# A change to a kernel

A Trainium2 kernel in Tile. Each change is traced through the code before it is run; then its result is given, and at the end why.

## The inputs

From the reference program:

~~~python
D_MODEL = 1024
BATCH = 1
SEQ = 512
DEPTH = 2
DEC_BATCH = 1
DEC_SEQ = 512
PAST_LEN = 128
N_MIXERS = 2
N_FGROUPS = 8
F_GROUP = D_MODEL // N_FGROUPS
HEAD_DIM = 128
N_HEADS = D_MODEL // HEAD_DIM
N_KV_HEADS = 2
KV_GROUP = N_HEADS // N_KV_HEADS
QKV_DIM = (N_HEADS + 2 * N_KV_HEADS) * HEAD_DIM
AXIS_DIM = HEAD_DIM // 2
ROPE_THETA = 10000.0
GRID_W = 64
Q_BLOCK = 128
D_FF = 4 * D_MODEL
EPS = 1e-6
kernel_name = "fourier_gqa_axial_hybrid_encoder"
_drawn_inputs = setup_inputs
def setup_inputs(seed: int = 0) -> dict:
    key = jax.random.key(seed)
    ks = jax.random.split(key, 16)
    n_a = (DEPTH + N_MIXERS - 1) // N_MIXERS
    n_b = DEPTH // N_MIXERS
    f32 = jnp.float32
    def w(k, shape, fan_in):
        return jax.random.normal(k, shape, f32) * (fan_in ** -0.5)
    def gain(k, shape):
        return 1.0 + 0.02 * jax.random.normal(k, shape, f32)
    return {
        "x_prompt": jax.random.normal(ks[0], (BATCH, SEQ, D_MODEL), f32),
        "x_sample": jax.random.normal(ks[1], (DEC_BATCH, DEC_SEQ, D_MODEL), f32),
        "fourier_norm": gain(ks[2], (n_a, D_MODEL)),
        "fourier_w_out": w(ks[3], (n_a, D_MODEL, D_MODEL), D_MODEL),
        "attn_norm": gain(ks[4], (n_b, D_MODEL)),
        "attn_w_qkv": w(ks[5], (n_b, D_MODEL, QKV_DIM), D_MODEL),
        "attn_q_norm": gain(ks[6], (n_b, HEAD_DIM)),
        "attn_k_norm": gain(ks[7], (n_b, HEAD_DIM)),
        "attn_w_o": w(ks[8], (n_b, N_HEADS * HEAD_DIM, D_MODEL), N_HEADS * HEAD_DIM),
        "mlp_norm": gain(ks[9], (DEPTH, D_MODEL)),
        "mlp_w_up": w(ks[10], (DEPTH, D_MODEL, D_FF), D_MODEL),
        "mlp_w_down": w(ks[11], (DEPTH, D_FF, D_MODEL), D_FF),
        "final_norm": gain(ks[12], (D_MODEL,)),
    }
def setup_inputs(seed=0):
    import zlib
    import numpy as np
    out = dict(_drawn_inputs(seed))
    spreads = {}
    factors = {'fourier_norm': 4.252,
     'attn_norm': 8.0,
     'attn_q_norm': 8.0,
     'attn_k_norm': 8.0,
     'final_norm': 2.895}
    for name, (base, spread) in spreads.items():
        noise = np.random.default_rng([zlib.crc32(name.encode()), seed]).standard_normal(out[name].shape)
        drawn = base * np.exp(spread * noise) if base else spread * noise
        out[name] = __import__('jax').numpy.asarray(drawn.astype(out[name].dtype))
    for name, factor in factors.items():
        out[name] = (out[name] * factor).astype(out[name].dtype)
    return out
~~~

## The kernel

This version passes the check below. Parts that the changes do not touch are left out, as marked.

~~~python
import math
from itertools import chain
from contextlib import nullcontext
import numpy as np
import concourse.bass as bass
import concourse.tile as tile
from concourse import mybir
from concourse._compat import with_exitstack
from concourse.masks import make_identity
F32 = mybir.dt.float32
F32R = mybir.dt.float32r
BF16 = mybir.dt.bfloat16
AF = mybir.ActivationFunctionType
ALU = mybir.AluOpType
AX = mybir.AxisListType
P = 128
D = 1024
S = 512
NSEQ = 2
NT = S // P
KC = D // P
# ... lines 22 to 25 left out
HD = 128
EPS = 1e-6
# ... lines 28 to 37 left out
def trunk_kernel(ctx, tc, x_in, xt_in, y_out, tables, rope, gfour, gcol, grow, gfin,
# ... lines 39 to 41 left out
    cons = ctx.enter_context(tc.tile_pool(name="cons", bufs=1))
# ... lines 43 to 46 left out
    sm = ctx.enter_context(tc.tile_pool(name="sm", bufs=24))
# ... lines 48 to 50 left out
    def nm(s):
        n_[0] += 1
        return f"{s}_{n_[0]}"
    def slot(shape, dt):
        return act.tile(shape, dt, tag="u4", name=nm("u"))
    def tm(shape=(P, 512), dt=F32):
        return tmp.tile(list(shape), dt, tag="t2", name=nm("t"))
    def small(n=4):
        return sm.tile([P, n], F32, tag="s", name=nm("s"), padded_shape=[P, 8])
    def ps():
        return psp.tile([P, 512], F32, tag="ps", name=nm("ps"))
    def f32(ap):
        return ap.bitcast(F32)
    def mm3(out, lh, ll, rh, rl, first, last):
        nc.tensor.matmul(out, lh, rh, start=first, stop=False)
        nc.tensor.matmul(out, lh, rl, start=False, stop=False)
        nc.tensor.matmul(out, ll, rh, start=False, stop=last)
    def split(dst_hi, dst_lo, src, eng=nc.vector):
        hi = nc.scalar.copy(dst_hi, src)
        return hi, eng.tensor_sub(dst_lo, src, f32(dst_hi))
# ... lines 71 to 75 left out
        nc.scalar.activation(dst_hi, src, AF.Copy, scale=scale)
        nc.vector.scalar_tensor_tensor(dst_lo, src, scale, f32(dst_hi), ALU.mult, ALU.subtract)
    def load_raw(src, shape=(P, 1024)):
# ... lines 79 to 87 left out
    def halves(raw, n=512, home=own, done=lambda x: None):
        hi, lo = home()
        done(split(hi[:, : 2 * n], lo[:, : 2 * n], raw)[1])
        return [(hi[:, i * n : (i + 1) * n], lo[:, i * n : (i + 1) * n]) for i in range(2)]
    def lent():
        return slot([P, 1024], F32R), slot([P, 1024], F32R)
    def load_w(src, eng=nc.vector, parts=1, home=own):
        raw = load_raw(src)
        w = home()
        for i in range(parts):
            sl = slice(i * 1024 // parts, (i + 1) * 1024 // parts)
# ... lines 99 to 103 left out
    def rsqrt(out, ss, n, inv, room=None):
        for step in rsqrt_steps(out, ss, n, inv, room=room):
            step()
    def rsqrt_steps(out, ss, n, inv, more=EPS, room=None):
        v, r = small(n)[:, :n], small(n)[:, :n]
        s, t = (small(n)[:, :n], small(n)[:, :n]) if room is None else (room[:, :n], room[:, n : 2 * n])
        return [
            lambda: nc.vector.tensor_scalar(v, ss, inv, more, ALU.mult, ALU.add),
            lambda: nc.scalar.activation(s, ss, AF.Sqrt, scale=inv, bias=eps[:, :1] if more is EPS else more),
            lambda: nc.vector.reciprocal(r, s),
            lambda: nc.vector.tensor_mul(t, r, r) if room is None else nc.scalar.activation(t, r, AF.Square),
            lambda: nc.vector.scalar_tensor_tensor(t, t, -0.5, v, ALU.mult, ALU.mult),
            lambda: nc.vector.scalar_tensor_tensor(out, t, 1.5, r, ALU.add, ALU.mult),
        ]
# ... lines 118 to 127 left out
    xs, acc, apart = {}, {}, {}
# ... lines 129 to 134 left out
    def square(q, fo, n=512, alone=False, first=0):
# ... lines 136 to 144 left out
    def sums(q, n=NT):
        o = ps()
        parts = [acc[q]] + ([apart.pop(q)] if q in apart else [])
# ... lines 148 to 165 left out
    class Blocks:
        def __init__(self, g0):
            self.g0, self.f, self.r, self.rows, self.b = g0, {}, {}, {}, {}
        def gain(self, q, fo):
            if (q, fo // 2) not in self.f:
                self.f[q, fo // 2] = slot([P, 2, 512], F32)
            nc.scalar.activation(self.f[q, fo // 2][:, fo % 2], xt(q, fo), AF.Copy,
                                 scale=gc[:, self.g0 + fo : self.g0 + fo + 1])
        def root(self, q):
            self.r[q] = small()
            ss, room = sums(q)
            rsqrt(self.r[q][:, :NT], ss, NT, 1.0 / D, room)
        def spread(self, q):
            self.rows[q] = spread(self.r[q])
        def norm(self, q, i):
# ... lines 181 to 186 left out
        def first(self, i):
# ... lines 188 to 220 left out
        def second_sums(self):
            f, t1, t2 = self.f, [], []
            for c in range(2):
                self.norm(1, c)
                yield
                self.norm(1, 2 + c)
# ... lines 227 to 247 left out
    xa = {}
    def load_x(q, t, queue=nc.sync):
        xa[q, t] = slot([P, D], F32)
        queue.dma_start(xa[q, t], x_in[q][t * P : (t + 1) * P, :])
    tabs, exact, nyqs = {}, [], []
    def put_nyq():
        nyqs.append(slot([P, 512], F32R))
# ... lines 255 to 261 stand in the diff
        exact.append(t)
    def w_pair(src, n, a):
        b = slot([P, D], F32)
        nc.sync.dma_start(a[:n], src[0])
        nc.sync.dma_start(b[:n], src[1])
        return a, b
    def begin():
        gr, g = slot([P, D], F32), cons.tile([P, KC], F32, name="g")
        nc.sync.dma_start(g, gfour)
# ... lines 271 to 280 stand in the diff
        for i in range(2):
            o = ps()
            for k in range(4):
                c = 4 * i + k
                nc.tensor.transpose(o[:, k * P : (k + 1) * P], g[:, c : c + 1].broadcast_to([P, P]), ident)
            halves.append(o)
        return gr, halves
    one = small(1)
# ... lines 289 to 299 left out
    nc.vector.memset(f32(filler), 1.0)
    def cosT(c):
        return tabs[2 * c][:, :516].rearrange("p (a b) -> p a b", a=2)
    def sinT():
        return tabs[1].rearrange("p (a b) -> p a b", a=2)
# ... lines 305 to 325 stand in the diff
        def plus_there(self, i):
            self.p[i] = self.xg[i][:, :512]
            nc.gpsimd.dma_start(self.p[i], self.xg[i][:, 512:], accum_op=ALU.add)
        def minus(self, i):
            self.m[i] = tm()
            nc.vector.tensor_sub(self.m[i], self.xg[i][:, :512], self.xg[i][:, 512:])
        def chain(self, a, b):
            for step in self.steps[a:b]:
                step()
            if b == 6 and self.c == 0 and self.q:
                self.rm = small(1)
                nc.gpsimd.tensor_mul(self.rm[:, :1], self.r[:, 1:2], mask)
# ... lines 338 to 355 stand in the diff
                return
            n = sm.tile([P, 2, 64], F32R, tag="ny", name=nm("ny"), bufs=2)
            nc.gpsimd.memset(f32(n), 0.0)
            n32 = sm.tile([P, 16], F32, tag="n32", name=nm("n32"), bufs=2)
            twice = n.rearrange("p i (r w c) -> p i w r c", r=2, w=4)
            rr = r[:, 1:2]
            if self.c == 0:
                rr, w = self.rm[:, :1], 16
                nc.vector.tensor_scalar(n32[:, 8:16], m2[:, 0:512:64], r[:, 1:2], None, ALU.mult)
            stt(n32[:, 0:8], m2[:, 0:512:64], rr, m1[:, 0:512:64], ALU.mult, ALU.add)
            stt(p1, p2, rr, p1, ALU.mult, ALU.add)
            stt(m2, m2, r[:, 1:2], m1, ALU.mult, ALU.subtract)
            src = n32[:, :w].rearrange("p (w c) -> p w c", c=8).unsqueeze(2).broadcast_to([P, w // 8, 2, 8])
            split(twice[:, 0, : w // 8], twice[:, 1, : w // 8], src)
            ny[self.q, self.c] = n
        def split_hi(self):
            h = [slot([P, 2, 512], F32R) for _ in range(2)]
            ee[self.q, self.c], oo[self.q, self.c] = h
            for x, y in zip(h, (self.p[0], self.m[1])):
                nc.scalar.copy(x[:, 0], y)
        def split_lo(self):
            for x, y in ((ee, self.p[0]), (oo, self.m[1])):
                x = x[self.q, self.c]
                nc.vector.tensor_sub(x[:, 1], y, f32(x[:, 0]))
        def split_even(self):
            e = slot([P, 2, 512], F32R)
            split(e[:, 0], e[:, 1], self.p[0])
            ee[self.q, self.c] = e
        def split_odd(self):
            o = slot([P, 2, 512], F32R)
            if self.c == 0:
                nc.scalar.activation(self.m[1][0:1, :], self.p[1][0:1, :], AF.Copy, scale=self.r[0:1, 1:2])
            split(o[:, 0], o[:, 1], self.m[1])
            oo[self.q, self.c] = o
        def split(self):
            self.split_even()
            self.split_odd()
    def seq_even(o, lhs, alt, c):
        if c == 1:
            nc.tensor.matmul(o, alt[0], tabs[0][:, 516:774], start=False, stop=False)
            nc.tensor.matmul(o, alt[1], tabs[0][:, 516:774], start=False, stop=False)
        mm3(o, lhs[0], lhs[1], cosT(c)[:, 0], cosT(c)[:, 1], c == 0, c == 1)
    def exact_even(k, j, o):
        nc.tensor.matmul(o[:, :258], parts[k][0][:, j * P : (j + 1) * P], cosX[k], start=k == 0, stop=k == 2)
# ... lines 400 to 406 stand in the diff
    def seq_part(q, j, c, o, v):
        js = slice(j * P, (j + 1) * P)
        seq_even(o[:, :258], [ee[q, c][:, i, js] for i in range(2)],
                 [oo[q, 0][:, i, js] for i in range(2)], c)
        cs = slice(c * 256, (c + 1) * 256)
        mm3(v[:, :256], oo[q, c][:, 0, js], oo[q, c][:, 1, js],
            sinT()[:, 0, cs], sinT()[:, 1, cs], c == 0, c == 1)
    def seq_evac(q, o, v):
        if q == 0:
            t = slot([P, 514], F32)
            nc.scalar.copy(t[:, :258], o[:, :258])
            nc.scalar.copy(t[:, 258:], v[:, :256])
            return t[:, :258], t[:, 258:]
        a, b = slot([P, 2, 258], F32R), tm((P, 2, 256), F32R)
        split(a[:, 0], a[:, 1], o[:, :258])
# ... lines 422 to 516 stand in the diff
            self.j = j
# ... lines 518 to 539 stand in the diff
            self.h = slot([P, 4, 64], F32R)
            nc.sync.dma_start(f32(self.h[:, 2:]), w_nyq)
            h, ab = self.h, f32(self.h[:, 2:])
            nc.gpsimd.tensor_sub(ab[:, 0], ab[:, 0], ab[:, 1])
# ... lines 544 to 551 stand in the diff
            return w[:, fo * P : (fo + 1) * P]
        for k in range(4):
            u = uv[q, k][:, :, c0 : c0 + n]
            for i, fo in enumerate(fos):
                mm3(o[i], lhs(ws[k][0], fo), lhs(ws[k][1], fo), u[:, 0], u[:, 1], k == 0,
                    k == 3 and extra is None)
        if extra is not None:
            for i, fo in enumerate(fos):
# ... lines 560 to 566 stand in the diff
        x = xt(q, fo)
        nc.vector.tensor_add(x[:, :257], o[:, :257], x[:, :257])
        nc.vector.tensor_add(x[:, 257:], o[:, 1:256], x[:, 257:])
    def odd_add(q, fo, o):
        x = xt(q, fo)
        nc.vector.tensor_add(x[:, 1:256], o[:, 1:256], x[:, 1:256])
        nc.vector.tensor_sub(x[:, 257:], x[:, 257:], o[:, 1:256])
    def odd_put(q, fo, o):
        x = xt(q, fo)
        nc.scalar.copy(x[:, 1:256], o[:, 1:256])
        nc.scalar.activation(x[:, 257:], o[:, 1:256], AF.Copy, scale=-1.0)
    def even_put(q, fo, o):
        x = xt(q, fo)
        both = x.rearrange("p (h n) -> p h n", h=2)
        nc.vector.tensor_add(both[:, :, 1:], o[:, 1:256].unsqueeze(1).broadcast_to([P, 2, 255]), both[:, :, 1:])
        nc.scalar.copy(x[:, 0:257:256], o[:, 0:257:256])
    def add_input(q, i):
        nc.gpsimd.dma_start(xs[q, i], xt_in[q][i], accum_op=ALU.add)
    ET = mybir.EngineType
# ... lines 586 to 710 stand in the diff
        blocks = Blocks(0)
        def hook1(at, j):
            if at == "seq":
                if j < 3:
                    square(0, j)
            else:
# ... lines 717 to 723 stand in the diff
            if fo < 4:
                for i in range(2 * fo, 2 * fo + 2):
                    blocks.gain(0, i)
                if fo != 2:
                    put_away(0, fo)
            if fo == 2:
                blocks.root(0)
            if fo == 3:
                blocks.spread(0)
            if 3 < fo:
                blocks.first(fo - 4)
# ... lines 735 to 737 left out
        def gain1(fo):
            blocks.gain(1, fo)
            if fo % 2:
                put_away(1, fo // 2)
        for fo in range(KC):
# ... lines 743 to 756 left out
        for fo in range(KC - 2, KC):
            gain1(fo)
    def project(q, fo, ws, parts, n=512):
        o, fs, x = ps(), slice(fo * P, (fo + 1) * P), xt(q, fo)
        for k in range(len(parts)):
            w, a = ws[k], parts[k]
            mm3(o[:, :n], w[0][:, fs], w[1][:, fs], a[0][:, :n], a[1][:, :n], k == 0, k == len(parts) - 1)
        nc.vector.tensor_add(x[:, :n], o[:, :n], x[:, :n])
    spill = [{op: [drm.tile([n, P, 512], F32, name=f"spill_{l}_{op}_{g}") for g, (_, n) in enumerate(GROUPS[l])]
              for op in ROW + SUM} for l in range(2)]
    plain = [drm.tile([P, 2, 512], F32, name=f"plain_{f}") for f in range(2 * PLAIN)]
    def product(o, w, h, first=True):
        n = len(h)
        for k in range(n):
            sl = slice(k * P, (k + 1) * P)
            for i, (x, y) in enumerate(((0, 0), (0, 1), (1, 0))):
                nc.tensor.matmul(o, w[x][:, sl], h[k][y], start=first and k + i == 0,
                                 stop=k == n - 1 and i == 2, skip_group_check=not first)
    wo_added = []
    def first_product(l, blocks, rows, ahead):
# ... lines 777 to 781 left out
        def squares(t, src):
            nc.scalar.activation(t, src, AF.Relu)
            nc.scalar.activation(t, t, AF.Square)
        class Pair:
# ... lines 786 to 791 left out
            def first(self):
# ... lines 793 to 908 left out
        for _ in todo:
# ... lines 910 to 937 left out
    def second_product(l, blocks, rows, late=lambda: None, ready=lambda m: None):
        e, new = [], [True] * 4
        there, owed = set(), []
        def fetch(op, g, n):
            h = []
            for k in range(0, n, 2):
                hi, lo = slot([P, 2, 512], F32R), slot([P, 2, 512], F32R)
                nc.sync.dma_start(f32(lo), spill[l][op][g][k : k + 2].rearrange("n p f -> p n f"))
                h.append((hi, lo))
            return h
# ... lines 948 to 951 left out
        def add(x, o):
# ... lines 953 to 976 left out
        class Row:
# ... lines 978 to 982 left out
            def split(self):
                self.w = rows_early.pop(self.m, None) or halves(self.raw, self.n * P, (own, narrow)[self.n == 2])
            def first(self):
# ... lines 986 to 993 left out
        class Sums:
# ... lines 995 to 1008 left out
            def split_4(self):
                hi, lo = (own, narrow)[self.n == 2]()
# ... lines 1011 to 1015 left out
            def go(self, i):
                m, x0, x1 = self.m, xs[0, self.m], xs[1, self.m]
# ... lines 1018 to 1020 left out
                first = bank not in self.o
# ... lines 1022 to 1028 left out
        steps = [(16 * g + 4 * m if i else 16 * g - 8 + 4 * m if g else m - 4, i, m, g, n)
# ... lines 1030 to 1076 left out
        for _, i, m, g, n in sorted(steps):
# ... lines 1078 to 1106 left out
        def hook():
            for x in later:
                x[0] += 1
            if later and later[0][0] > 2:
                _, op, g, h = later.pop(0)
                b.pop(op, None)
                puts.extend(put(op, h))
                held[op] = g
# ... lines 1115 to 1168 left out
    def token_scale(q):
        r = sm.tile([P, NT], F32, tag="rs", name=nm("rs"), bufs=2)
        ss, room = sums(q)
# ... lines 1172 to 1209 left out
    def head_squares(raw, h0, n, ss, scale=1.0):
# ... lines 1211 to 1214 left out
    def norm_rope(raw, nh, table, ts, outs, ss=None, step=None, eng=nc.vector, scale=None):
        n = nh * len(ts)
        step = nh if step is None else step
        if ss is None:
            ss = small(n)
# ... lines 1220 to 1222 left out
        steps = (log_steps if eng is nc.gpsimd else rsqrt_steps)(r[:, :n], ss[:, :n], n, 1.0 / HD)
# ... lines 1224 to 1232 left out
        for h0 in range(0, n, step):
# ... lines 1234 to 1244 left out
            for b in range(2):
                sl, other = slice(b * 64, b * 64 + 64), slice(64 - b * 64, 128 - b * 64)
# ... lines 1247 to 1288 left out
    def values(q, h, pts):
# ... lines 1290 to 1301 left out
        if q == 0:
            hi, lo = heads_out.b[name][-1]
# ... lines 1304 to 1310 left out
    def keep():
        r = load_parts(0)
        yield
        for m in range(4):
            x1, x2, y1, y2 = [x[:, i : i + 512] for x in r for i in (0, 512)]
# ... lines 1316 to 1320 left out
            def add(out, a, b, op=ALU.subtract):
# ... lines 1322 to 1345 left out
        elif i in (8, 9):
# ... lines 1347 to 1376 left out
    def tile_qkv(cg, q, t):
# ... lines 1378 to 1389 left out
        outs = [qr[q, 2 * cg + i][:, t] for i in range(2)]
# ... lines 1391 to 1393 left out
        nc.scalar.activation(raw, o, AF.Copy, scale=r)
        return norm_rope(raw, 4, rt["q"], [t], outs)
    with tc.manual_schedule(engines={ET.Activation, ET.DVE}):
        for cg in (2, 0, 1):
            later = next_ws({2: 0, 0: 1}[cg]) if cg != 1 else iter(())
            for q in range(NSEQ):
# ... lines 1400 to 1405 left out
                for t in range(NT if (cg, q) != (1, 1) else 2):
                    if (cg, q, t) == (1, 1, 0):
                        first = transpose_q(0, 0)
# ... lines 1409 to 1425 left out
    raw, ss = slot([P, 1024], F32), small(8)
# ... lines 1427 to 1432 left out
        for _ in turned:
# ... lines 1434 to 1469 left out
    def add(x, o):
# ... lines 1471 to 1544 left out
    for f in range(2 * PLAIN):
        raw = load_raw(plain[f], (P, 2, 512))
        hi, lo = slot([P, 2, 512], F32R), slot([P, 2, 512], F32R)
# ... lines 1548 to 1552 left out
    class Out:
        def __init__(self, parts=1):
# ... lines 1555 to 1558 left out
        def root(self, i):
            more = small(1)[:, 0:1]
            steps = rsqrt_steps(self.r, self.ss[:, i : i + 1], 1, 1.0 / D, more)
            if i > 1:
                nc.vector.tensor_add(more, self.ss[:, 0:1], self.ss[:, 1:2])
            nc.vector.tensor_scalar(more, more if i > 1 else self.ss[:, 0:1], 1.0 / D, EPS, ALU.mult, ALU.add)
            return steps
    class OutT:
        def __init__(self, q, n):
            self.q, self.n, self.r, self.y = q, n, small(n), []
        def gain(self, fo):
            if fo % 2 == 0:
                self.y.append(slot([P, 2, self.n * P], F32))
            nc.scalar.activation(self.y[fo // 2][:, fo % 2], xt(self.q, fo)[:, : self.n * P], AF.Copy,
                                 scale=gc[:, 3 * KC + fo : 3 * KC + fo + 1])
        def root(self):
            ss, room = sums(self.q, self.n)
            rsqrt(self.r[:, : self.n], ss, self.n, 1.0 / D, room)
# ... lines 1577 to 1589 left out
    with tc.manual_schedule(engines={ET.PE, ET.Activation, ET.DVE, ET.Pool, ET.SP}):
        oa, ob, oc, oe = OutT(0, 4), OutT(1, 2), Out(2), Out(3)
        for fo in range(KC):
# ... lines 1593 to 1596 left out
        for fo in range(KC):
# ... lines 1598 to 1609 left out
        def tile(t, c0, c1, at=0, mid=lambda: None):
            o = ps()[:, : c1 - c0]
            for k in range(len(ats)):
                ak, wk = ats[k][1], ws[k]
                cols = slice(t * P, (t + 1) * P)
                mm3(o, ak[0][:, cols], ak[1][:, cols], wk[0][:, c0:c1], wk[1][:, c0:c1], k == 0, k == len(ats) - 1)
                if k == at:
                    mid()
            return o
        def add(x, o, c0, c1):
            nc.vector.tensor_add(x[:, c0:c1], o, x[:, c0:c1])
        def gain(x, y, i):
            sl = slice(i * 512, i * 512 + 512)
            nc.vector.tensor_mul(y[:, sl], x[:, sl], gf[:, sl])
# ... lines 1624 to 1637 left out
        root = oc.root(1)
        for step in root[:2]:
            step()
        ob.write(3)
        for step in root[2:]:
            step()
        add(z, o[0], *groups[0])
        write(y[0], oc.r, slice(0, 512))
# ... lines 1646 to 1648 left out
        add(z, o[1], *groups[1])
        oe.square(z[:, 512:768], 1)
        gain(z, y[1], 0)
        add(z, o[2], *groups[2])
        root = oe.root(2)
        oe.square(z[:, 768:], 2)
        nc.vector.tensor_mul(y[1][:, 512:768], z[:, 512:768], gf[:, 512:768])
        root[0]()
        root[1]()
        write(y[0], oc.r, slice(512, 1024))
        nc.sync.dma_start(y_out[2][:P, 512:], y[0][:, 512:])
        nc.vector.tensor_mul(y[1][:, 768:], z[:, 768:], gf[:, 768:])
        for step in root[2:]:
            step()
        write(y[1], oe.r, slice(768, 1024))
        for c0, c1, queue in ((0, 512, nc.sync), (512, 768, nc.scalar)):
            nc.vector.tensor_scalar(y[1][:, c0:c1], y[1][:, c0:c1], oe.r, None, ALU.mult)
            c2 = 1024 if c0 else c1
            queue.dma_start(y_out[2][P:, c0:c2], y[1][:, c0:c2])
TOK = np.concatenate([np.arange(128), [256], np.arange(511, 384, -1),
                      np.arange(128, 256), np.arange(384, 256, -1)])
TOKT = np.concatenate([np.arange(257), np.arange(511, 256, -1)])
_D0 = np.arange(8)[:, None] * 128
FEA = np.concatenate([(_D0 + np.arange(64)).reshape(-1),
                      (_D0 + np.concatenate([[64], np.arange(127, 64, -1)])).reshape(-1)])
def _constants():
# ... lines 1675 to 1677 left out
    ang = 2.0 * np.pi * ((s * n) % S) / S
    co = np.cos(ang)
    co[:, 257] = 0.0
    alt = np.zeros((P, 258))
    alt[0, :257] = 1.0 - 2.0 * (n[0, :257] % 2)
    def parts(x):
# ... lines 1684 to 1686 left out
        hi = short(x)
        return np.concatenate([hi, short(x - hi)], axis=1)
    dcos = np.concatenate([parts(co[:P]), alt], axis=1).astype(f)
    si = np.sin(ang[:, :256])
    si[0] = 0.0
    dsin = parts(np.concatenate([si[:P], si[P:]], axis=1)).astype(f)
# ... lines 1693 to 1695 left out
    norm = 1.0 / math.sqrt(S * P)
    c2, s2 = np.cos(a2), np.sin(a2)
    c2[0] = (e[0] % 2 == 0) * 1.0
    c2[:, 0] = (d[:, 0] % 2 == 0) * 1.0
    feat = np.zeros((P, 846))
    for g in range(2):
# ... lines 1702 to 1708 stand in the diff
            for r in (0, 32):
                feat[2 * j + g + r, c0 : c0 + 64] = (e[0] % 2) * norm
    dalt = np.concatenate([parts(co[P:]), feat[:, 256:334]], axis=1).astype(f)
    dfeat = parts(feat[:, :256]).astype(f)
    row = np.repeat(np.arange(S // GRID_W, dtype=f), GRID_W)
    col = np.tile(np.arange(GRID_W, dtype=f), S // GRID_W)
    inv = (f(ROPE_THETA) ** (-np.arange(0, HD // 2, 2, dtype=f) / f(HD // 2))).astype(f)
    ar, ac = row[:, None] * inv[None, :], col[:, None] * inv[None, :]
    c = np.concatenate([np.cos(ar), np.cos(ac), np.cos(ar), np.cos(ac)], axis=1).astype(f)
    sn = np.concatenate([-np.sin(ar), -np.sin(ac), np.sin(ar), np.sin(ac)], axis=1).astype(f)
# ... lines 1719 to 1726 stand in the diff
    import concourse.bacc as _bacc
    import concourse.tile as _tile
    from concourse.bass_utils import run_bass_kernel_spmd as _run
    i = {k: np.asarray(v) for k, v in inputs.items()}
    dcos, dsin, dalt, dfeat, xtab0, xtab1, xtab2, rope = _constants()
    def cols(g):
        return g.reshape(KC, P).T
    def rows(x):
        return x.reshape(S, D)[TOK][:, FEA]
    def pairs(x):
        return x.reshape(S, D)[TOKT].T.reshape(4, 2, P, S).swapaxes(1, 2)
    def down(p0, n, blocks):
        w = i["mlp_w_down"].reshape(2, NF // 2, 2, P, 4, 2, P)[:, p0 : p0 + n]
        return np.stack([w[:, :, int(b[1]) - 1, :, :, int(b[0]) - 1].transpose(0, 3, 2, 1, 4).reshape(2, 4, P, n * P)
                         for b in blocks.split()], axis=3)
    halves = np.arange(HD).reshape(2, 2, 32).swapaxes(0, 1).reshape(HD)
    swap = np.concatenate([halves[64:], halves[:64]])
    nqk = NH + NKV
    cqkv = np.concatenate([(np.arange(nqk)[:, None] * HD + halves).reshape(-1),
# ... lines 1746 to 1748 left out
    arrays = {
        "x0": rows(i["x_prompt"]),
        "x1": rows(i["x_sample"]),
# ... lines 1752 to 1762 left out
        "gcol": np.concatenate([cols(i["mlp_norm"][0]), cols(i["attn_norm"][0]),
                                cols(i["mlp_norm"][1]), cols(i["final_norm"])], axis=1),
        "grow": np.stack([qg[halves], qg[swap], kg[halves], kg[swap]])[None],
        "gfin": i["final_norm"][None],
        "w_four": wf[FEA].reshape(2, 4, P, D),
        "w_nyq": np.stack([wf[0::P].reshape(P, 64), wf[64::P].reshape(P, 64)], axis=1),
# ... lines 1769 to 1771 left out
        "w_down": i["mlp_w_down"][1].reshape(NF, P, D)[: 2 * PLAIN],
# ... lines 1773 to 1780 left out
    ap = {k: nc.dram_tensor(k, v.shape, mybir.dt.from_np(v.dtype), kind="ExternalInput").ap()
          for k, v in arrays.items()}
    outs = [nc.dram_tensor(n, s, F32, kind="ExternalOutput").ap()
            for n, s in (("y0", (4, P, 2, S)), ("y1", (4, P, 2, S // 2)), ("y2", (S // 2, D)))]
    with _tile.TileContext(nc) as tc:
        trunk_kernel(tc, [ap["x0"], ap["x1"]], [ap["xt0"], ap["xt1"]], outs,
# ... lines 1787 to 1799 left out
~~~

## The check

Each version is built for the chip and then run in the instruction-level simulator with its race detector on. The run must end, and the outputs must be finite and agree with the reference within bounds. A version can fail by a data race, a semaphore race, a deadlock, NaN or inf, wrong values, a read of memory that it has not written, or a refusal by the build. The simulator fills memory that was never written with NaN and refuses most reads of bytes that still belong to an earlier tile. Tile gives a tile its slot at its first write; tiles of one tag take their slots in the order in which the code first writes them, while other ready work may be reordered; a deadlock over slots is found when the kernel is built.

## Change 1, to the kernel above

~~~diff
--- before.py
+++ after.py
@@ -255,7 +255,7 @@
         nc.scalar.copy(nyqs[0], exact[2][:, 334:846])
     def table(k):
         tabs[k] = slot([P, D], F32R)
-        nc.gpsimd.dma_start(tabs[k][:, : tables[k].shape[-1]], tables[k])
+        nc.sync.dma_start(tabs[k][:, : tables[k].shape[-1]], tables[k].bitcast(F32R))
     def exact_table(k):
         t = slot([P, D], F32)
         nc.sync.dma_start(t[:, : tables[k].shape[-1]], tables[k])
@@ -271,10 +271,9 @@
         load_x(0, 0, nc.scalar)
         load_x(0, 1)
         exact_table(4)
-        for t in range(2, 4):
-            load_x(0, t)
+        load_x(0, 2)
         exact_table(5)
-        exact_table(6)
+        load_x(0, 3)
         nc.scalar.activation(one[:, :1], one[:, :1], AF.Sqrt)
         idle(ps(), 12)
         halves = []
@@ -305,21 +304,37 @@
     def ft(i):
         return tabs[3][:, :512].rearrange("p (a b) -> p a b", a=2)[:, i]
     ee, oo, ny, parts = {}, {}, {}, []
-    def eights(x):
-        return x[:, 0:512:64].unsqueeze(1).broadcast_to([P, 5, 8])
+    def eights(x, n):
+        return x[:, 0:512:64].unsqueeze(1).broadcast_to([P, n, 8])
+    def nyq_tiles(n):
+        t = sm.tile([P, n, 2, 4, 8], F32, tag="ny", name=nm("ny"), bufs=2, padded_shape=[P, 2, 2, 4, 8])
+        return [t[:, i] for i in range(n)]
+    def odd_sums(k):
+        s = small(8)
+        x = parts[k][0].rearrange("p (g d i) -> p g d i", g=8, i=2)[:, :, :, 1]
+        nc.vector.tensor_reduce(s, x, AX.X, ALU.add)
+        return s
+    def put_sums(k, s):
+        nc.scalar.copy(parts[k][2][:, :, 1:], s.unsqueeze(1).unsqueeze(1).broadcast_to([P, 2, 3, 8]))
     class Front:
         def __init__(self, q, c):
             self.q, self.c = q, c
             self.ss, self.r = small(2), small(2)
-            self.steps = rsqrt_steps(self.r[:, :2], self.ss[:, :2], 2, 1.0 / D)
+            if q == 0 and c == 0:
+                self.apart = [rsqrt_steps(self.r[:, i : i + 1], self.ss[:, i : i + 1], 1, 1.0 / D) for i in range(2)]
+            else:
+                self.steps = rsqrt_steps(self.r[:, :2], self.ss[:, :2], 2, 1.0 / D)
             self.xg, self.p, self.m = [None] * 2, [None] * 2, [None] * 2
         def squares(self, i):
             sumsq(xa[self.q, 2 * self.c + i], self.ss[:, i : i + 1])
-        def gain(self, i, k=None, o=None):
+        def root(self, i, a, b):
+            for step in self.apart[i][a:b]:
+                step()
+        def gain(self, i, k=None, o=None, eng=nc.vector):
             if self.xg[i] is None:
                 self.xg[i] = slot([P, D], F32)
             sl = slice(0, D) if k is None else slice(k * 512, k * 512 + 512)
-            nc.vector.tensor_mul(self.xg[i][:, sl], xa[self.q, 2 * self.c + i][:, sl], gr[:, sl] if o is None else o)
+            eng.tensor_mul(self.xg[i][:, sl], xa[self.q, 2 * self.c + i][:, sl], gr[:, sl] if o is None else o)
         def plus(self, i):
             self.p[i] = tm()
             nc.vector.tensor_add(self.p[i], self.xg[i][:, :512], self.xg[i][:, 512:])
@@ -338,18 +353,20 @@
         def scale(self, some=slice(0, 2)):
             for x in (self.m[0], self.p[0])[some]:
                 nc.scalar.activation(x, x, AF.Copy, scale=self.r[:, 0:1])
-        def scale_both(self, i):
+        def table(self, i):
+            t = exact[i][:, :514]
+            nc.scalar.activation(t, t, AF.Copy, scale=self.r[:, i : i + 1])
+        def low(self, i):
             if i == 0:
-                self.n = sm.tile([P, 2, 5, 8], F32, tag="ny", name=nm("ny"), bufs=2, padded_shape=[P, 2, 8, 8])
-            for out, x in ((self.p[i], self.p[i]), (self.n[:, i], eights(self.m[i])), (self.m[i], self.m[i])):
-                nc.scalar.activation(out, x, AF.Copy, scale=self.r[:, i : i + 1])
-            parts.append((self.p[i], self.m[i], self.n[:, i]))
+                self.n = nyq_tiles(2)
+            nc.scalar.copy(self.n[i][:, :, 0], eights(self.m[i], 2))
+            parts.append((self.p[i], self.m[i], self.n[i]))
         def combine(self):
             (p1, p2), (m1, m2), r, w = self.p, self.m, self.r, 8
             stt = nc.vector.scalar_tensor_tensor
             if self.q == 0:
-                n = sm.tile([P, 5, 8], F32, tag="ny", name=nm("ny"), bufs=2, padded_shape=[P, 16, 8])
-                stt(n, eights(m2), r[:, 1:2], eights(m1), ALU.mult, ALU.add)
+                n, = nyq_tiles(1)
+                stt(n[:, :, 0], eights(m2, 2), r[:, 1:2], eights(m1, 2), ALU.mult, ALU.add)
                 stt(m2, m2, r[:, 1:2], m1, ALU.mult, ALU.subtract)
                 stt(p1, p2, r[:, 1:2], p1, ALU.mult, ALU.add)
                 parts.append((p1, m2, n))
@@ -400,7 +417,7 @@
     def exact_odd(k, j, v):
         nc.tensor.matmul(v[:, :256], parts[k][1][:, j * P : (j + 1) * P], sinX[k], start=k == 0, stop=k == 2)
     def exact_nyq(k, o):
-        nc.tensor.matmul(o[0:40, :258], parts[k][2].rearrange("p a b -> p (a b)"), cosX[k], start=k == 0, stop=k == 2)
+        nc.tensor.matmul(o[0:56, :258], parts[k][2].rearrange("p a b c -> p (a b c)")[:, :56], cosX[k], start=k == 0, stop=k == 2)
     def seq_nyq(q, c, o):
         seq_even(o[0:40, :258], [ny[q, c][:, i, 0:40] for i in range(2)],
                  [ny[q, 0][:, i, 8:48] for i in range(2)], c)
@@ -422,95 +439,101 @@
         split(b[:, 0], b[:, 1], v[:, :256])
         return a, b
     uv, un = {}, {}
-    def feat_nyq(u, j, first):
+    def feat_nyq(u, j):
         nyt = nyqs[0][:, j * P : (j + 1) * P]
-        nc.tensor.matmul(u[:, :258], nyt, an, start=first, stop=not first)
-        return u
-    def feat_stage(q, j, a, b, an, en, u=None):
-        if q == 0:
-            nc.tensor.matmul(u[:, :258], ftX[:, :P], a, start=False, stop=True)
-        else:
-            u = ps()
-            mm3(u[:, :258], ft(0)[:, 0:P], ft(1)[:, 0:P], a[:, 0], a[:, 1], True, False)
-            feat_nyq(u, j, False)
-        v = ps()
-        pick = slice(6 - 2 * j, 78 - 2 * j)
-        if q == 0:
-            nc.tensor.matmul(v[:, :256], ftX[:, P:], b, start=True, stop=True)
-            nc.tensor.matmul(en[0:72, :258], pickX[:, pick], a, start=j == 0, stop=j == 3)
-        else:
-            mm3(v[:, :256], ft(0)[:, P:], ft(1)[:, P:], b[:, 0], b[:, 1], True, True)
-            ent = tabs[2][:, 516:594][:, pick]
-            nc.tensor.matmul(en[0:72, :258], ent, a[:, 0], start=j == 0, stop=False)
-            nc.tensor.matmul(en[0:72, :258], ent, a[:, 1], start=False, stop=j == 3)
+        nc.tensor.matmul(u[:, :258], nyt, an, start=False, stop=True)
+    def feat_split(q, j, u, v):
         t = slot([P, 2, 512], F32R)
         split(t[:, 0, 0:257], t[:, 1, 0:257], u[:, :257])
         split(t[:, 0, 257:], t[:, 1, 257:], v[:, 1:256])
         uv[q, j] = t
+    def feat_stage(q, j, a, b, an, en):
+        u, v = ps(), ps()
+        pick = slice(6 - 2 * j, 54 - 2 * j)
+        mm3(u[:, :258], ft(0)[:, 0:P], ft(1)[:, 0:P], a[:, 0], a[:, 1], True, False)
+        feat_nyq(u, j)
+        mm3(v[:, :256], ft(0)[:, P:], ft(1)[:, P:], b[:, 0], b[:, 1], True, True)
+        ent = tabs[2][:, 516:594][:, pick]
+        nc.tensor.matmul(en[0:48, :258], ent, a[:, 0], start=j == 0, stop=False)
+        nc.tensor.matmul(en[0:48, :258], ent, a[:, 1], start=False, stop=j == 3)
+        feat_split(q, j, u, v)
+    def feat_exact(a, b):
+        u, v = ps(), ps()
+        nc.tensor.matmul(v[:, :256], ftX[:, P:], b, start=True, stop=True)
+        nc.tensor.matmul(u[:, :258], ftX[:, :P], a, start=True, stop=False)
+        return u, v
     def nyq_out(q, en):
-        t = slot([P, 258], F32R)[0:72]
-        nc.scalar.copy(t, en[0:72, :258])
-        nc.vector.tensor_sub(t[64:72], en[64:72, :258], f32(t[64:72]))
+        t = slot([P, 258], F32R)[0:48]
+        nc.scalar.copy(t, en[0:48, :258])
+        nc.vector.tensor_sub(t[32:48], en[32:48, :258], f32(t[32:48]))
         un[q] = t
     an = slot([P, 258], F32R)
     nc.gpsimd.memset(f32(an), 0.0)
     def idle(o, n):
         for _ in range(n):
             nc.tensor.matmul(o[:, :256], filler, filler.unsqueeze(1).broadcast_to([P, 2, P]), start=True, stop=True)
-    def transform(q, mid=lambda: None, hook=lambda at, j: None):
-        on, ov = ps(), [(ps(), ps()) for _ in range(3)]
-        if q == 0:
-            for k in range(2):
-                for j in range(3):
-                    exact_even(k, j, ov[j][0])
-                exact_nyq(k, on)
-                for j in range(3):
-                    exact_odd(k, j, ov[j][1])
-            mid()
-            exact_nyq(2, on)
-        else:
-            seq_nyq(q, 0, on)
-            for j in range(3):
-                seq_part(q, j, 0, *ov[j])
-            mid()
-            seq_nyq(q, 1, on)
-        en = ps()
+    def put_an(on):
         nc.scalar.copy(an[0:40], on[0:40, :258])
         nc.vector.tensor_sub(an[32:40], on[32:40, :258], f32(an[32:40]))
+    def put_low(on):
+        norm = 1.0 / math.sqrt(S * P)
+        low = slot([P, 258], F32R)[0:56]
+        nc.scalar.activation(low, on[0:56, :258], AF.Copy, scale=norm)
+        nc.vector.scalar_tensor_tensor(low[32:56], on[32:56, :258], norm, f32(low[32:56]), ALU.mult, ALU.subtract)
+        un[0] = low
+    def transform(q, hook):
+        on, ov = ps(), [(ps(), ps()) for _ in range(3)]
+        seq_nyq(q, 0, on)
+        for j in range(3):
+            seq_part(q, j, 0, *ov[j])
+        seq_nyq(q, 1, on)
+        en = ps()
+        put_an(on)
         ab = []
         for j in range(3):
-            if q == 0:
-                exact_odd(2, j, ov[j][1])
-                exact_even(2, j, ov[j][0])
-            else:
-                seq_part(q, j, 1, *ov[j])
+            seq_part(q, j, 1, *ov[j])
             ab.append(seq_evac(q, *ov[j]))
             hook("seq", j)
-        us = [None] * 4
-        if q == 0:
-            us[0] = feat_nyq(ps(), 0, True)
-        feat_stage(q, 0, *ab[0], an, en, us[0])
+        feat_stage(q, 0, *ab[0], an, en)
         hook("feat", 0)
         o3 = ps(), ps()
-        if q == 0:
-            for k in range(3):
-                exact_even(k, 3, o3[0])
-            for k in range(3):
-                exact_odd(k, 3, o3[1])
-        else:
-            for c in range(2):
-                seq_part(q, 3, c, *o3)
+        for c in range(2):
+            seq_part(q, 3, c, *o3)
         ab.append(seq_evac(q, *o3))
         hook("seq", 3)
-        if q == 0:
-            us[1:] = [feat_nyq(ps(), j, True) for j in range(1, 4)]
-        feat_stage(q, 1, *ab[1], an, en, us[1])
-        hook("feat", 1)
-        feat_stage(q, 2, *ab[2], an, en, us[2])
-        hook("feat", 2)
-        feat_stage(q, 3, *ab[3], an, en, us[3])
+        for j in range(1, 3):
+            feat_stage(q, j, *ab[j], an, en)
+            hook("feat", j)
+        feat_stage(q, 3, *ab[3], an, en)
         nyq_out(q, en)
         hook("feat", 3)
+    def transform_exact(mid, hook):
+        ov = [(ps(), ps()) for _ in range(4)]
+        for k in range(2):
+            for j in range(4):
+                exact_even(k, j, ov[j][0])
+            for j in range(4):
+                exact_odd(k, j, ov[j][1])
+        mid()
+        ab = []
+        for j in range(4):
+            exact_odd(2, j, ov[j][1])
+            exact_even(2, j, ov[j][0])
+            ab.append(seq_evac(0, *ov[j]))
+            hook("seq", j)
+        on = ps()
+        for k in range(3):
+            exact_nyq(k, on)
+        put_an(on)
+        put_low(on)
+        hook("an", 0)
+        o = [feat_exact(*ab[j]) for j in range(2)]
+        for j in range(4):
+            feat_nyq(o[j][0], j)
+            feat_split(0, j, *o[j])
+            hook("feat", j)
+            if 0 < j < 3:
+                o.append(feat_exact(*ab[j + 1]))
     we, wo = {}, []
     class Fold:
         def __init__(self, j):
@@ -518,22 +541,28 @@
             a = rawp.tile([P, D], F32, tag="raw", name=nm("raw")) if j < 3 else slot([P, D], F32)
             self.a, self.b = w_pair(w_four[:, j], P, a)
         def minus(self):
-            nc.vector.tensor_sub(self.b, self.a, self.b)
-            nc.gpsimd.dma_start(self.a, w_four[1, self.j], accum_op=ALU.add)
+            self.d = slot([P, D], F32)
+            nc.vector.tensor_sub(self.d, self.a, self.b)
+        def plus(self):
+            nc.gpsimd.tensor_add(self.a, self.a, self.b)
+        def odd_hi(self):
+            self.o = lent()
+            nc.scalar.copy(self.o[0], self.d)
+        def odd_lo(self):
+            nc.vector.tensor_sub(self.o[1], self.d, f32(self.o[0]))
+            wo.append(self.o)
         def odd(self):
-            hi, lo = lent()
-            split(hi, lo, self.b)
-            wo.append((hi, lo))
+            self.odd_hi()
+            self.odd_lo()
         def even_hi(self):
             self.w = own()
             nc.scalar.copy(self.w[0], self.a)
         def even_lo(self):
-            w = self.w
-            nc.vector.tensor_sub(w[1], self.a, f32(w[0]))
-            we[self.j] = w
+            nc.vector.tensor_sub(self.w[1], self.a, f32(self.w[0]))
+            we[self.j] = self.w
     class FoldNyq:
         def __init__(self):
-            self.w = slot([P, D], F32R)[0:72]
+            self.w = slot([P, D], F32R)[0:56]
             nc.gpsimd.memset(f32(self.w), 0.0)
             self.d = drm.tile([2, 8, D], F32, name="nyq")
         def load(self):
@@ -544,8 +573,9 @@
             nc.gpsimd.tensor_copy(h[:, 0], ab[:, 0])
             nc.gpsimd.tensor_sub(h[:, 1], ab[:, 0], f32(h[:, 0]))
             nc.gpsimd.dma_start(self.d.rearrange("i a (b f) -> (a b) i f", b=16), f32(h[:, :2]))
-            for r, i in ((0, 0), (32, 1), (64, 0)):
-                nc.gpsimd.dma_start(f32(self.w[r : r + 8]), self.d[i])
+        def fetch(self):
+            for r, i in ((8, 0), (16, 1), (40, 0)):
+                nc.sync.dma_start(f32(self.w[r : r + 8]), self.d[i])
     def outs(q, fos, ws, c0, n, extra=None):
         o = [ps()[:, :n] for _ in fos]
         def lhs(w, fo):
@@ -560,7 +590,7 @@
                 nc.tensor.matmul(o[i], lhs(extra[0], fo), extra[1], start=False, stop=True)
         return o
     def even_outs(q, fos):
-        return outs(q, fos, we, 0, 258, (wn.w, un[q]))
+        return outs(q, fos, we, 0, 258, (wn.w[: 48 if q else 56], un[q]))
     def odd_outs(q, fos):
         return outs(q, fos, wo, 256, 256)
     def even_add(q, fo, o):
@@ -586,125 +616,142 @@
     with tc.manual_schedule(engines={ET.PE, ET.Activation, ET.DVE, ET.Pool, ET.SP}):
         gr, halves_gr = begin()
         gc = cons.tile([P, 4 * KC], F32, name="gc")
-        cosX = [exact[0][:, :258], exact[0][:, 514:772], exact[1][:, 256:514]]
-        sinX = [exact[0][:, 258:514], exact[1][:, :256], exact[1][:, 514:770]]
-        ftX, pickX = exact[2][:, :256], exact[2][:, 256:334]
+        cosX = [exact[0][:, :258], exact[1][:, :258], exact[0][:, 514:772]]
+        sinX = [exact[0][:, 258:514], exact[1][:, 258:514], exact[1][:, 514:770]]
         f0, f1, wn = Front(0, 0), Front(0, 1), FoldNyq()
+        g0, g1 = [Front(1, c) for c in range(2)]
+        idle(ps(), 20)
+        f0.squares(0)
+        f0.gain(0, 0, halves_gr[0])
+        f0.root(0, 0, 2)
+        nc.scalar.copy(gr[:, :512], halves_gr[0])
+        f0.gain(0, 1, halves_gr[1])
+        nc.scalar.copy(gr[:, 512:], halves_gr[1])
+        f0.root(0, 2, 6)
+        f0.table(0)
+        f0.plus(0)
+        f0.minus(0)
+        f0.squares(1)
+        f1.gain(0, eng=nc.gpsimd)
+        f1.gain(1, eng=nc.gpsimd)
         wn.load()
-        idle(ps(), 39)
-        f0.squares(0)
-        for k in range(2):
-            f0.gain(0, k, halves_gr[k])
-            nc.scalar.copy(gr[:, k * 512 : k * 512 + 512], halves_gr[k])
-        f0.minus(0)
-        f0.plus(0)
-        f0.squares(1)
-        f0.gain(1, 0)
-        f0.chain(0, 6)
+        fold = [Fold(0)]
+        exact_table(6)
+        fold += [Fold(j) for j in range(1, 4)]
+        for t in range(NT):
+            load_x(1, t)
+        nc.sync.dma_start(gc, gcol)
+        wn.fetch()
+        f0.gain(1)
+        f0.root(1, 0, 2)
         f1.squares(0)
-        f0.scale_both(0)
-        f0.gain(1, 1)
-        f0.minus(1)
-        f0.plus(1)
-        f1.gain(0)
+        f0.root(1, 2, 6)
+        f0.table(1)
         f1.squares(1)
         f1.chain(1, 2)
-        f0.scale_both(1)
-        f1.minus(0)
-        f1.gain(1)
-        fold = [Fold(j) for j in range(2)]
+        f0.plus(1)
+        f0.minus(1)
+        f0.low(0)
+        f0.low(1)
+        ftX = exact[2][:, :256]
         def mid():
+            f1.minus(0)
+            f1.plus(0)
             f1.chain(0, 1)
-            f1.plus(0)
             f1.chain(2, 6)
             f1.scale()
+            put_nyq()
             f1.minus(1)
             f1.plus(1)
             f1.combine()
-            put_nyq()
-            fold[0].minus()
-            fold.append(Fold(2))
-            fold.append(Fold(3))
-            for t in range(NT):
-                load_x(1, t)
-            nc.sync.dma_start(gc, gcol)
-        g0, g1 = [Front(1, c) for c in range(2)]
+            sums3.extend(odd_sums(k) for k in range(3))
+        sums3 = []
         def hook0(at, j):
             if at == "seq":
-                if j == 0:
-                    fold[1].minus()
-                    fold[0].odd()
-                elif j == 2:
-                    fold[2].minus()
-                    fold[1].odd()
+                if j == 1:
+                    for k in range(3):
+                        put_sums(k, sums3[k])
                 elif j == 3:
-                    fold[3].minus()
-                    fold[2].odd()
+                    for f in fold[:2]:
+                        f.minus()
+                        f.plus()
+                    fold[0].odd_hi()
+            elif at == "an":
+                fold[0].odd_lo()
+            elif j == 0:
+                fold[1].odd()
+                fold[2].minus()
+                fold[2].plus()
+            elif j == 2:
+                g0.squares(0)
+                fold[2].odd()
             elif j == 3:
+                fold[3].minus()
+                fold[3].plus()
+                g0.squares(1)
+                g0.chain(1, 2)
                 fold[3].odd()
-                g0.squares(0)
-                g0.gain(0)
-                g0.minus(0)
-                g0.plus_there(0)
-                g0.squares(1)
-                g0.gain(1)
-                g0.minus(1)
-                g0.plus_there(1)
-        transform(0, mid, hook0)
+        transform_exact(mid, hook0)
         for i in range(4):
             xs[0, i] = slot([P, 2, 512], F32)
+        for i in range(2):
+            g0.gain(i, eng=nc.gpsimd)
         o = odd_outs(0, range(KC))
-        g0.chain(0, 2)
-        fold[0].even_hi()
-        fold[1].even_hi()
+        g0.minus(0)
+        g0.plus_there(0)
+        g0.chain(0, 1)
         g0.chain(2, 6)
+        for j in range(4):
+            fold[j].even_hi()
         fold[0].even_lo()
         fold[1].even_lo()
+        g0.minus(1)
+        g0.plus_there(1)
+        fold[2].even_lo()
+        fold[3].even_lo()
+        g1.gain(0, eng=nc.gpsimd)
+        odd_put(0, 0, o[0])
         g0.scale(slice(0, 1))
-        fold[2].even_hi()
-        fold[2].even_lo()
-        odd_put(0, 0, o[0])
-        fold[3].even_hi()
-        fold[3].even_lo()
-        for fo in range(1, 4):
+        odd_put(0, 1, o[1])
+        g0.scale(slice(1, 2))
+        g1.gain(1, eng=nc.gpsimd)
+        g1.minus(0)
+        g1.plus_there(0)
+        odd_put(0, 2, o[2])
+        g1.squares(0)
+        for fo in range(3, 5):
             odd_put(0, fo, o[fo])
-        g0.scale(slice(1, 2))
-        g1.gain(0)
-        for fo in range(4, 6):
-            odd_put(0, fo, o[fo])
-        g0.combine()
         for k in range(4):
             table(k)
-        for fo in range(6, 8):
-            odd_put(0, fo, o[fo])
-        g1.minus(0)
-        g1.plus_there(0)
-        g0.split_even()
-        g1.gain(1)
-        g0.split_odd()
+        g1.squares(1)
+        g1.chain(1, 2)
+        odd_put(0, 5, o[5])
         def even(fo):
             even_put(0, fo, even_outs(0, [fo])[0])
             if fo % 2:
                 add_input(0, fo // 2)
-        g1.squares(0)
         even(0)
+        g0.combine()
+        g0.split_even()
+        g0.split_odd()
+        for fo in range(6, 8):
+            odd_put(0, fo, o[fo])
         g1.minus(1)
         g1.plus_there(1)
-        g1.squares(1)
         even(1)
         even(2)
-        g1.chain(0, 2)
+        g1.chain(0, 1)
+        g1.chain(2, 6)
+        g1.scale(slice(0, 1))
         even(3)
-        g1.chain(2, 6)
+        g1.scale(slice(1, 2))
         even(4)
-        g1.scale(slice(0, 1))
+        g1.combine()
         even(5)
-        g1.scale(slice(1, 2))
+        g1.split_hi()
+        g1.split_lo()
         even(6)
-        g1.combine()
-        g1.split_hi()
         even(7)
-        g1.split_lo()
         put_away(0, 2)
         load_xs(1, xt_in[1])
         raws = [load_raw(w_up[0, 2 * p]) for p in range(4)]
@@ -717,7 +764,7 @@
                 square(0, 3 + j)
                 if j == 3:
                     square(0, 7)
-        transform(1, hook=hook1)
+        transform(1, hook1)
         for fo in range(KC):
             e, = even_outs(1, [fo])
             even_add(1, fo, e)
@@ -1702,7 +1749,7 @@
         sl = slice(64 * g, 64 * g + 64)
         feat[sl, 64 * g : 64 * g + 64] = c2 * norm
         feat[sl, P + 64 * g : P + 64 * g + 64] = s2 * norm
-        for r in (0, 32, 64):
+        for r in (8, 16, 40):
             feat[sl, 256 + 6 + g + r] = (d[:, 0] % 2) * norm
         for j in range(4):
             c0 = 334 + j * P + 64 * g
@@ -1719,8 +1766,8 @@
     rope = np.stack([c, sn])[:, TOKT].reshape(2, NT, P, HD).transpose(2, 0, 1, 3)
     cb = co[:P].copy()
     cb[0] = alt[0]
-    x0 = np.concatenate([co[:P], -si[:P], cb], axis=1).astype(f)
-    x1 = np.concatenate([si[:P], co[P:], si[P:]], axis=1).astype(f)
+    x0 = np.concatenate([co[:P], -si[:P], co[P:]], axis=1).astype(f)
+    x1 = np.concatenate([cb, si[:P], si[P:]], axis=1).astype(f)
     x2 = feat.astype(f)
     return dcos, dsin, dalt, dfeat, x0, x1, x2, np.ascontiguousarray(rope)
 def kernel(**inputs):
~~~

### Trace

1. Inventory, in diff order.
- `table(k)`: queue gpsimd becomes sync, source gains `.bitcast(F32R)`, destination stays the F32R slot `tabs[k]`.
- `begin`: loads reordered, `exact_table(6)` moved out.
- `eights`, `nyq_tiles`, `odd_sums`, `put_sums`: `ny` tiles take shape `[P, n, 2, 4, 8]`; three new small tiles.
- `Front`: separate roots for f0, `gain(eng=)`, `table`, `low`.
- `exact_nyq`: 56 rows, was 40.
- Feature stage: `en` has 48 rows, was 72; new `feat_exact`, `put_an`, `put_low`, `transform_exact`.
- `Fold`: new slot `d`, gpsimd add. `FoldNyq`: 56 rows, fetch on sync at rows 8, 16, 40.
- Main sequence: reordered, `cosX`/`sinX` re-indexed.
- Constants: `feat` column offsets 8, 16, 40; `x0`, `x1` regrouped.

2. `table(k)`. The tile is `tabs[k] = slot([P, D], F32R)`. The new line is `nc.sync.dma_start(tabs[k][:, : tables[k].shape[-1]], tables[k].bitcast(F32R))`. Loop `for k in range(4): table(k)`: k=0 `dcos`, 258+258+258 = 774 columns; k=1 `dsin`, 1024; k=2 `dalt`, 516+78 = 594; k=3 `dfeat`, 512. All fit in 1024, so the shapes agree. The question is whether the SP queue may carry this dtype pair. The Trainium skill's DMA page says that casting in a DMA is for GpSimd's software descriptors only, that a float32r source is read as float32 so that a float32r destination always casts, and that this split is enforced at build time. The bitcast changes only the source's name for the bytes: it is read as float32, while the destination is float32r. So the DMA counts as a cast issued from SP.

3. Does another line make step 2 legal? Other printed sync loads into F32R tiles view the destination as F32: `nc.sync.dma_start(f32(lo), spill...)`, `nc.sync.dma_start(f32(self.h[:, 2:]), w_nyq)`, and the new `nc.sync.dma_start(f32(self.w[r : r + 8]), self.d[i])`. The removed line put the F32-to-F32R load on `nc.gpsimd`, the engine that may cast. `table` has no `f32(...)` around its destination, and it runs for all four k. The refusal comes at k=0, while the kernel is traced or built.

4. Tables for the exact transform. `x0` = co[:P] (0:258), -si[:P] (258:514), co[P:] (514:772). `x1` = cb (0:258), si[:P] (258:514), si[P:] (514:770). `cosX` takes 0:258 of `exact[0]`, 0:258 of `exact[1]`, 514:772 of `exact[0]`; `sinX` takes 258:514 of each and 514:770 of `exact[1]`. Each index matches its block. `f0.table(i)` scales `exact[i][:, :514]` per partition by `r[:, i]`, which is exactly the cos and sin blocks paired with unscaled `parts[0]` and `parts[1]`; block 514 onward stays unscaled for `parts[2]`, scaled by `f1.scale()` and `combine`. The factor moved from one operand to the other.

5. Are all columns of the `ny` tiles written before `exact_nyq`? `low` and `combine` write `[:, :, 0]`, `put_sums` writes `[:, :, 1:]` with `[P, 2, 3, 8]`. The hook at `("seq", 1)` runs `put_sums` for k = 0, 1, 2; `exact_nyq` comes after j = 3. `sums3` is filled in `mid()`, before the hook. Columns 0:56 are therefore written. The padded size is 2·2·4·8·4 = 512 bytes, as with `[P, 2, 8, 8]`.

6. Row meaning. `on` rows 0–7 and 32–39 hold the alternating features, 8–31 and 40–55 the odd sums. `put_an` copies 0–39; the `nyqs` rows set from `feat` are `2 * j + g + r` for r in 0, 32, that is 0–7 and 32–39, so rows 8–31 meet zero weights. `put_low` makes rows 0–31 high and 32–55 low parts. `wn.w` is zero except 8–15 (d[0]), 16–23 (d[1]) and 40–47 (d[0]): high·high, low weight·high, high weight·low. For q = 1, `pick` is `slice(6 - 2j, 54 - 2j)`; column 6+g+r lands at g+r+2j, for j=0 at 8, 9 and for j=3 at 14, 15, within 48. The q = 1 product uses `wn.w[:48]`. The values agree.

7. Is the odd sum the same quantity as the removed `en`? `pickX` held (d mod 2)·norm per 64-feature group; `odd_sums` reduces index i = 1 over `g=8`, giving `[P, 8]` in group order 2j+g, and `put_low` applies `norm`. It is linear in the tokens, so summing before the transform is equal.

8. PSUM. `transform_exact` opens 4 pairs, 8 tiles. `odd_outs(0, range(KC))` already held 8 open at once in the passing code, so 8 one-bank slots exist. `on` and the `feat_exact` tiles follow the evacuations; at most 1 + 4 are live. `u` starts in `feat_exact` with `start=True` and ends in `feat_nyq` with `start=False`, alone in its bank, so no other group clears its bits.

9. Pool work. `eng.tensor_mul` on gpsimd reads `xa` and `gr`, both SBUF; `f1.gain` passes no PSUM operand. `Fold.plus` reads a, b in SBUF. `Fold.minus` reads `a` before `plus` overwrites it; Tile orders that pair. `wn.fetch` reads DRAM tile `d` after the gpsimd store in `load`, and Tile tracks that tile.

10. Slot supply. `Fold.d` adds a `u4` tile per fold, with `b` free after `plus`. The pool's `bufs` is in lines left out, so the sum cannot be formed; no deadlock follows from printed lines.

11. Weighing. Steps 4 to 9 leave arithmetic and ordering intact; step 10 stays open. Step 2 does not depend on schedule or data: a float32r destination on the SP queue is a casting DMA, reserved for GpSimd and checked at build. Being certain and earliest, it ranks first. The forecast is a refusal by the build at the first `table(k)`.

Verdict before the run: the build refuses it (chance of passing: 10 in 100).

### Result

The version was refused by the build.

~~~text
ValueError: only gpsimd can initiate dmas that cast (dtypes that differ, or float32r to float32r), but attempted to cast in_=AP(tensor=DRamTensorHandle(name='dcos', shape=VecI64([128, 774]), dtype=dt.float32r, base_partition=0, manual_sbuf_range=None, manual_base_name=None, donated_from=None), offset=0, ap=[[774, 128], [1, 774]], const_val=None, runtime_checks=(), dep_tracking_offset=None) to out=AP(tensor=Tile(name='u_145_586', shape=VecI64([128, 1024]), dtype=dt.float32r, base_partition=0, manual_sbuf_range=None, manual_base_name=None, donated_from=None), offset=0, ap=[[1024, 128], [1, 774]], const_val=None, runtime_checks=(), dep_tracking_offset=None)
  line 1833, in kernel: trunk_kernel(tc, [ap["x0"], ap["x1"]], [ap["xt0"], ap["xt1"]], outs,
  line 725, in trunk_kernel: table(k)
  line 258, in table: nc.sync.dma_start(tabs[k][:, : tables[k].shape[-1]], tables[k].bitcast(F32R))
~~~

## Trying a fix

Step 2 found this fault: the message's `out` is `tabs[0]`, F32R [128, 1024], and its `in_` is the bitcast `dcos`, 774 columns, float32r to float32r on SP. Step 3 names the cure: view the destination through `f32(...)` and leave `tables[k]` as F32.

~~~diff
--- before.py
+++ after.py
@@ -256,5 +256,5 @@
     def table(k):
         tabs[k] = slot([P, D], F32R)
-        nc.sync.dma_start(tabs[k][:, : tables[k].shape[-1]], tables[k].bitcast(F32R))
+        nc.sync.dma_start(f32(tabs[k][:, : tables[k].shape[-1]]), tables[k])
     def exact_table(k):
         t = slot([P, D], F32)
~~~

Both sides are now F32, so SP makes a plain copy for all four tables. The conversion that the gpsimd load made is gone; `parts` applies `short` to both halves, and the remaining entries are 0, ±1 or 1/256, so the matmuls likely see the same values. The main risk is hidden by the refusal: the `u4` slot count and the order on SP and Pool, since `Fold.d` adds a slot and the `bufs` line is left out. Chance of passing: 80 in 100.

The patched version was refused by the build.

~~~text
DOES NOT COMPILE: [INTERNAL_ERROR] [NCC_INLA001] Unhandled exception with message: === BIR verification failed ===
Reason: Instruction output is consumed by FP32r matmult I-799 but is not rounded to FP32r
Instruction: I-587
Opcode: DMACopy
Instruction Source: (DMACopy: I-587)Source Kernel "kernel:"File "kernel.py",line 258
Output index: 0
Argument AP:
Access Pattern: [[1024,128],[1,774]]
Offset: 0
Memory Location: {u_145_586}@SB<0,83840>(128x4096)#Internal DebugInfo: <u_145_586||[128, 1024]>
[cut]
~~~

### A second try, on top of the first

The first cause held, but its patch fell short: SP's cast is gone, and the build now wants the rounding that the cast supplied. I-587 is the DMA at line 258; its access pattern of 774 columns in a 1024-wide row is `dcos` going into `tabs[0]`, tile `u_145_586`. I-799 is a float32r matmul reading it, through `cosT` or `alt`. The F32 view leaves an input's bytes unrounded by name, whatever values they hold; the message is cut after this instruction. `table` serves k = 0 to 3, so all four loads share the fault. A repair needs a producer that writes float32r. SP may not cast, while staging plus a copy would take further slots; the removed gpsimd line supplies the rounding directly. Only that line goes back. The `fetch` loads use the same F32 views as their passing predecessors, from rounded `h`.

~~~diff
--- before.py
+++ after.py
@@ -256,5 +256,5 @@
     def table(k):
         tabs[k] = slot([P, D], F32R)
-        nc.sync.dma_start(f32(tabs[k][:, : tables[k].shape[-1]]), tables[k])
+        nc.gpsimd.dma_start(tabs[k][:, : tables[k].shape[-1]], tables[k])
     def exact_table(k):
         t = slot([P, D], F32)
~~~

GpSimd may cast, and its float32r output satisfies the matmul rule for all four tables. On Pool the loads now stand between `g1.plus_there(0)` and `g1.plus_there(1)`; the slots they wait for should not need that later Pool work, because `g1.combine` follows `g0.split_even`, whose slots come after the tables'. The open risks are the `u4` count, with `bufs` left out, and a race or value fault that no run has reached yet. Chance of passing: 82 in 100.

The patched version passed the check.

The run confirms that gpsimd loads into float32r satisfy the build; it proves no general slot supply for `u4`, whose `bufs` both forecasts left open, and the patched version was not run on a chip. The patch cures the fault and gives up the sync queue for the four tables; the rest of the change stays. In the first cause, "Step 3 names the cure" is false: step 3 only observes other loads' `f32(...)` views. In the second, "A repair needs a producer that writes float32r" is too strict: `fetch` writes `wn.w` through an F32 view, and that load passed.

## Why change 1 failed

Two rules decide the case. By the first message, and by the Trainium skill's DMA page, a float32r destination always casts, and only GpSimd may issue a casting DMA; equal dtype names do not remove the cast.

By the second message, the build also refuses an output that a float32r matmul consumes and that is not rounded to float32r. An `f32(...)` view makes the sync DMA a plain copy, which the first rule allows, but from the F32 input table it rounds nothing, so the second refuses it. Whether the tables' values already fit float32r rests on `short`, whose body is left out; the build refused the F32 copy all the same.

Before the change, the gpsimd load protected the tables on both counts: it might cast, and the cast was the rounding. Printed loads through `f32(...)` do not contradict this: those of `lo` and `fetch` read DRAM tiles, `spill` and `self.d`, and not an F32 input, and `w_nyq` is loaded into `h`, which no matmul reads. `wn.w` does go into a float32r matmul, and its load through the F32 view passed all the same; the build's exact rule is not printed. Constant fills such as `nc.gpsimd.memset(f32(an), 0.0)` pass as well, so an F32 view of a matmul operand is not refused in itself.

On a chip. The build refuses this version, so no program exists and nothing reaches a chip.

The trace in hindsight. The forecast was right. Step 2 decided it, reading the destination as float32r and the bitcast as a change of name only; step 3 showed that `table` lacks the `f32(...)` view of other sync loads. That view proved not to be enough: the trace asked who may cast, and not what rounds the bytes for the matmul. The second fault was the first patch's own. Both refusals came before anything was simulated. The patched version then passed, which agrees with the verdict of steps 4 to 9 on arithmetic and ordering. Step 10, left open over `bufs`, met no deadlock in that version.

To carry over. When a load into a float32r tile moves from gpsimd to another queue, check the destination's dtype: bitcasting the source to float32r still leaves a cast, which only gpsimd may issue. Viewing the destination as F32 removes the cast and with it the rounding, which the build asks for when an F32 input is loaded straight into a float32r matmul's operand.
